# A change to a kernel

A Trainium2 kernel in raw Bass. Each change is traced through the code before it is run; then its result is given, and at the end why.

## The inputs

From the reference program:

~~~python
D_MODEL = 1024
BATCH = 1
SEQ = 512
DEPTH = 2
N_MIXERS = 2
N_SSD_LAYERS = (DEPTH + 1) // 2
N_HGRN_LAYERS = DEPTH // 2
SSD_EXPAND = 2
SSD_D_INNER = SSD_EXPAND * D_MODEL
SSD_HEAD_DIM = 64
SSD_N_HEADS = SSD_D_INNER // SSD_HEAD_DIM
SSD_N_GROUPS = 4
SSD_HEADS_PER_GROUP = SSD_N_HEADS // SSD_N_GROUPS
SSD_D_STATE = 128
SSD_CONV_WIDTH = 4
SSD_CHUNK = 128
SSD_BC_DIM = SSD_N_GROUPS * SSD_D_STATE
SSD_CONV_DIM = SSD_D_INNER + 2 * SSD_BC_DIM
SSD_IN_DIM = SSD_D_INNER + SSD_CONV_DIM + SSD_N_HEADS
HGRN_EXPAND = 128
HGRN_N_HEADS = D_MODEL // HGRN_EXPAND
HGRN_HEAD_V = D_MODEL // HGRN_N_HEADS
HGRN_CHUNK = 64
HGRN_IN_DIM = 4 * D_MODEL
D_FF = 4 * D_MODEL
PLE_DIM = 256
DEEPNORM_ALPHA = (2.0 * DEPTH) ** 0.25
DEEPNORM_BETA = (8.0 * DEPTH) ** -0.25
LN_EPS = 1e-5
RMS_EPS = 1e-5
DEPTH_2 = 1
N_MEM = 256
MIX_WIDTH = D_MODEL
MEM_HEADS = 4
MEM_WIDTH = MIX_WIDTH // 4
MEM_HEAD_DIM = MEM_WIDTH // MEM_HEADS
MAIN_WIDTH = MIX_WIDTH - MEM_WIDTH
MLA_HEADS = 12
def setup_inputs(seed=0):
    out = dict(first_inputs(seed))
    for name, value in second_inputs(seed + 1).items():
        if name != "x":
            out[name + "_2"] = value
    return out
def setup_inputs(seed=0):
    import zlib
    import numpy as np
    out = dict(_drawn_inputs(seed))
    spreads = {}
    factors = {'ssd_conv_b': 6.378,
     'ssd_d': 8.0,
     'ssd_norm_w': 8.0,
     'hgrn_norm_w': 8.0,
     'norm_g_l0_2': 8.0,
     'q_norm_g_l0_2': 8.0,
     'kv_norm_g_l0_2': 8.0,
     'mem_norm_g_l0_2': 8.0,
     'final_norm_g_2': 2.785}
    for name, (base, spread) in spreads.items():
        noise = np.random.default_rng([zlib.crc32(name.encode()), seed]).standard_normal(out[name].shape)
        drawn = base * np.exp(spread * noise) if base else spread * noise
        out[name] = __import__('jax').numpy.asarray(drawn.astype(out[name].dtype))
    for name, factor in factors.items():
        out[name] = (out[name] * factor).astype(out[name].dtype)
    return out
~~~

## The kernel

This version passes the check below. Parts that the changes do not touch are left out, as marked.

~~~python
from contextlib import ExitStack
import numpy as np
import concourse.bass as bass
from concourse import mybir
ALU = mybir.AluOpType
ACT = mybir.ActivationFunctionType
AX = mybir.AxisListType
F32 = mybir.dt.float32
I32 = mybir.dt.int32
F32R = mybir.dt.float32r
ds = bass.ds
P = 128
T = 512
NT = T // P
# ... lines 15 to 30 left out
S_HPG = S_HEADS // S_GROUPS
# ... lines 32 to 44 left out
Q_LORA, KV_LORA, ROPE = 384, 256, 32
HR = ROPE // 2
NOPE, V_HEAD = 64, 64
QK = NOPE + ROPE
# ... lines 49 to 51 left out
A_SCALE = 1.0 / float(np.sqrt(QK))
# ... lines 53 to 81 left out
class Banks:
    def __init__(self):
        self.before = [0] * 8
        self.table = {}
    def stage(self, stage, uses, turns=1):
# ... lines 87 to 93 left out
        for b in range(8):
            self.before[b] += per[b] * turns
    def at(self, stage, name, i=0):
# ... lines 97 to 100 left out
def build(nc, x, p, cst, par_a, par_b, w_ssd, w_dt, dt_bias, a_log, d_skip, w_ssd_out, w_hgrn, w_hgrn_out,
          ln_g, ln_b, w_mlp1, w_mlp2, w_gate, w_proj, mem, pos, w_mla, w_uq, w_ukv, w_mem, w_mla_out, fin_g, out):
    with ExitStack() as ctx:
# ... lines 104 to 234 left out
        q_tok = carve(NT, A_HEADS * QK)
        k_tok = carve(NT, A_HEADS * QK)
# ... lines 237 to 243 left out
        kT_hi, kT_lo = part("kT_hi", 18944, 2, T), part("kT_lo", 19968, 2, T)
# ... lines 245 to 247 left out
        hq, hk = [heads_flat[:, n * 2 * NT * QK:(n + 1) * 2 * NT * QK].rearrange("p (a t q) -> p a t q", a=2, t=NT) for n in range(2)]
# ... lines 249 to 257 left out
        turns = carve(NT, HR)
# ... lines 259 to 268 left out
        uq_hi, uq_lo = part("uq_hi", 4608, KQ, A_HEADS * QK), part("uq_lo", 8064, KQ, A_HEADS * QK)
# ... lines 270 to 282 left out
        bank_full = [sem(f"bank_full{b}") for b in range(8)]
# ... lines 284 to 297 left out
        def sig(name):
            if name not in named:
                named[name] = sem(name)
            return named[name]
# ... lines 302 to 313 left out
        def norm_banks(stage, first=4):
# ... lines 315 to 330 left out
        banks.stage("hgrn", [(n, b) for n, b in (("q", 0), ("f", 1), ("vg0", 2), ("vg1", 3))]
                    + [(("lev", n), 4 + n % 2) for n in range(LEVELS + 1)]
                    + [("kt", 6), (("st", 0), 7), (("st", 1), 6), (("st", 2), 7), ("o", 6), ("ot", 7)], H_HEADS)
# ... lines 334 to 351 left out
        def head_banks(name=lambda *n: n, turns=True, scores=True):
            return [(name("next_s", t), t) for t in range(NT) if scores] + ([(name("qt"), 5), (name("kt"), 4)] if turns else []) \
                + [(name("pt", t), 6 + t % 2) for t in range(NT)] + [(name("o"), 4)]
        for h in range(M_HEADS):
            banks.stage(f"mem{h}", head_banks(turns=h >= 2))
        banks.stage("heads", [u for par in range(2) for u in head_banks(lambda *n, par=par: (par,) + n)], A_HEADS // 2 - 1)
        banks.stage("last_head0", head_banks(turns=False))
        banks.stage("last_head1", head_banks(turns=False, scores=False))
# ... lines 360 to 373 left out
        def slot_of(stage, n=0):
# ... lines 375 to 381 left out
        def landed(pe, stage, n=0, i=0, per=0):
            u = unit0[stage] + n
            pe.wait_ge(units_landed[u % 2], LAND * (u // 2 + 1) + i * (LAND * (per // 2)))
        def wait_taken(eng, stage, name, i=0):
            b, n = banks.at(stage, name, i)
            eng.wait_ge(bank_free[b], n + 1)
        def wait_full(eng, stage, name, i=0):
# ... lines 389 to 391 left out
        def wait_filled_before(eng, stage, name, i=0):
# ... lines 393 to 399 left out
        def _(sp):
# ... lines 401 to 446 left out
            for dst, src in ((dbias, dt_bias), (aneg, a_log), (dskip, d_skip)):
                sp.dma_start(dst, src.partition_broadcast(P)).then_inc(ssd_small_in, 16)
# ... lines 449 to 488 left out
            def load_proj(stage, i):
                s, done = slot_free(stage)
                dst = s[:, 0:KP * D].rearrange("p (k n) -> p k n", k=KP)
                src = w_proj[i].rearrange("(k p) n -> p k n", p=P)
                for c in range(4):
                    sp.dma_start(dst[:, :, c * 256:(c + 1) * 256], src[:, :, c * 256:(c + 1) * 256]).then_inc(done, 16)
# ... lines 495 to 526 left out
            for name, w, nk, width in (("uq", w_uq, KQ, A_HEADS * QK), ("ukv", w_ukv, KKV, A_HEADS * 2 * NOPE)):
                s, done = slot_free(name)
                dst = s[:, 0:nk * width].rearrange("p (k n) -> p k n", k=nk)
                src = w.rearrange("(k p) n -> p k n", p=P)
                q = width // 4
                for c in range(4):
                    sp.dma_start(dst[:, :, c * q:(c + 1) * q], src[:, :, c * q:(c + 1) * q]).then_inc(done, 16)
# ... lines 534 to 540 left out
        def _(pe):
            def claim(stage, name, i=0):
                b, n = banks.at(stage, name, i)
                if not isinstance(n, int) or n > 0:
                    pe.wait_ge(bank_free[b], n)
                return b
            def turn(b, cols, src, kp=P, mp=P):
                return pe.transpose(psum[0:mp, b, cols:cols + kp], src, con[0:kp, C_ID:C_ID + kp])
            def turn_rows(stage, src, t, wait_sem, n, hs=range(2)):
                pe.wait_ge(wait_sem, n)
                for h in hs:
                    b = claim(stage, (t, h))
                    for c in range(4):
                        m = turn(b, c * P, src[:, t, (4 * h + c) * P:(4 * h + c + 1) * P])
# ... lines 555 to 574 left out
            for t in range(NT):
                pe.wait_ge(x_in[t], 16)
                for h in range(2):
                    b = claim("start", ("x", t, h))
                    for c in range(4):
                        m = turn(b, c * P, x_rows[:, t, (4 * h + c) * P:(4 * h + c + 1) * P])
# ... lines 581 to 591 left out
            turn(b, 0, s_par[0:A_ROWS, 0, :], A_ROWS).then_inc(bank_full[b], 1)
            b = claim("start", "par_b")
            turn(b, 0, s_par[0:B_ROWS, 1, :], B_ROWS).then_inc(bank_full[b], 1)
# ... lines 595 to 613 left out
            def y_turn(stage, g):
                for c in range(NT):
                    pe.wait_ge(sig("y_normed"), g * NT + c + 1)
                    b = claim(stage, ("yt", c))
                    for k in range(4):
                        m = turn(b, k * P, xr[:, c, k * P:(k + 1) * P])
                    m.then_inc(bank_full[b], 1)
            def ssd_group(g):
# ... lines 622 to 639 left out
                def x_turn(mm_):
                    pe.wait_ge(sig("conv_silu"), g * 6 + (3 + mm_))
                    b = claim(stage, ("xt", mm_))
                    for t in range(NT):
                        m = turn(b, t * P, cv[:, (mm_ + 2) % 3, t * P:(t + 1) * P])
# ... lines 645 to 680 left out
                for t in range(NT):
                    m = turn(b, t * P, BT[:, t * P:(t + 1) * P])
# ... lines 683 to 719 left out
            def turn_p():
                pe.wait_ge(p_in, 16 * DEPTH)
                for i in range(DEPTH):
                    for k in range(KP):
                        b = claim("p_turn", ("p", i, k))
                        for t in range(NT):
                            m = turn(b, t * P, s_p[i][:, t, k * P:(k + 1) * P])
# ... lines 727 to 932 left out
            def hgrn_turn(h):
                wait_taken(pe, "hgrn", "o", h)
                b = claim("hgrn", "ot", h)
                for c in range(NT):
                    m = turn(b, c * P, o_s[:, c, :])
# ... lines 938 to 942 left out
            def hgrn_core(par, i, first=False, last=False):
                h = 2 * i + par
                nxt = (1 - par, i + par)
                def turn_keys():
                    pe.wait_ge(sig("kend_ready"), h + 1)
                    b = claim("hgrn", "kt", h)
                    for c in range(NT):
                        m = turn(b, c * P, kend[:, c * P:(c + 1) * P])
# ... lines 951 to 975 left out
                wait_taken(pe, "hgrn", "kt", h)
# ... lines 977 to 1012 left out
            def mem_turn(m_):
                pe.wait_ge(sig("mem_normed"), m_ + 1)
                for h in range(2):
                    b = claim("memT", (m_, h))
                    for c in range(4):
                        m = turn(b, c * P, mem_tok[:, m_, (4 * h + c) * P:(4 * h + c + 1) * P])
                    m.then_inc(bank_full[b], 1)
            gate_tile(1, 1, 0)
            mem_turn(0)
            gate_tile(1, 1, 1)
            mem_turn(1)
            gate_tile(1, 1, 2)
            gate_tile(1, 1, 3)
            norms[0] += 1
            def mla_turn(t):
                turn_rows("norm_mla", rn, t, norm_ready, NT * 2 * DEPTH + t + 1)
            mla_turn(0)
            mla_turn(1)
            for m_ in range(MT):
                for h in range(2):
                    wait_taken(pe, "memT", (m_, h))
            landed(pe, "mem")
            w = as_k(slot_of("mem"))
            for c in range(2):
                b = claim("memkv", ("k", c))
                for k in range(KD):
                    m = pe.matmul(psum[:, b, 0:NMEM], w[:, k, c * P:(c + 1) * P], memT[:, k, :], **first_and_last(k, KD))
                    if c == 0 and k == 0:
                        m.then_inc(units_begun, 1)
                m.then_inc(bank_full[b], 1)
            mla_turn(2)
            for m_ in range(MT):
                b = claim("memkv", ("v", m_))
                for k in range(KD):
                    m = pe.matmul(psum[:, b, 0:MEM_W], memT[:, k, m_ * P:(m_ + 1) * P], w[:, k, MEM_W:2 * MEM_W],
                                  **first_and_last(k, KD))
                m.then_inc(bank_full[b], 1)
            mla_turn(3)
            def by_tokens(stage, n, width, name, **results):
                times_parts(stage, n, lambda t, k: (m_hi[:, k, t * P:(t + 1) * P], f_lo[:, k, t * P:(t + 1) * P],
                                                    w_hi[:, k, 0:width], w_lo[:, k, 0:width]),
                            lambda t: (stage, name(t)), width=width, **results)
            for t in range(NT):
                for h in range(2):
                    wait_taken(pe, "norm_mla", (t, h))
                by_tokens("cq", 0, Q_LORA, lambda t: t, cs=(t,), begins=t == 0, ends=t == NT - 1)
            for t in range(NT):
                by_tokens("ckv", 0, KV_LORA + ROPE, lambda t: t, cs=(t,), begins=t == 0, ends=t == NT - 1)
            times_parts("qm", 0, lambda c, k: (w_hi[:, k, c * P:(c + 1) * P], w_lo[:, k, c * P:(c + 1) * P], m_hi[:, k, :], f_lo[:, k, :]),
                        lambda c: ("qm", c), cs=range(2))
            def lora_turn(stage, name, src, nk, t):
                wait_taken(pe, name, t)
                b = claim(stage, t)
                for c in range(nk):
                    m = turn(b, c * P, src[:, t, c * P:(c + 1) * P])
                m.then_inc(bank_full[b], 1)
            lora_turn("loraq", "cq", cq_n, KQ, 0)
            lora_turn("loraq", "cq", cq_n, KQ, 1)
            by_tokens("mgate", 0, HALF, lambda t: (0, t))
            lora_turn("loraq", "cq", cq_n, KQ, 2)
            lora_turn("loraq", "cq", cq_n, KQ, 3)
            for t in range(NT):
                by_tokens("mgate", 1, HALF, lambda t: (1, t), cs=(t,), begins=t == 0, ends=t == NT - 1)
            for t in range(NT):
                lora_turn("lorakv", "ckv", ckv_n, KKV, t)
            def from_lora(stage, left, right, nk, cols, n, t):
                b = claim(stage, (n, t))
                tokens, taken = slice(t * P, (t + 1) * P), slice(n * cols, (n + 1) * cols)
                for k in range(nk):
                    if n == 0 and t == 0:
                        pe.wait_ge(sig(f"{stage}_low"), k + 1)
                    m = passes(psum[:, b, 0:cols], (left[0][:, k, tokens], left[1][:, k, tokens]),
                               (right[0][:, k, taken], right[1][:, k, taken]), k == 0, k == nk - 1)
                    if n == 0 and t == 0 and k == 0:
                        m.then_inc(units_begun, 1)
                m.then_inc(bank_full[b], 1)
            def q_rows(n, t):
                from_lora("uq", (cqT_hi, cqT_lo), (uq_hi, uq_lo), KQ, Q_LORA, n, t)
            def kv_rows(n, t):
                from_lora("ukv", (ckvT_hi, ckvT_lo), (ukv_hi, ukv_lo), KKV, HALF, n, t)
            def mem_scores(h, t, b):
                r0 = M_HEAD * (h % 2)
                return pe.matmul(psum[:, b, 0:NMEM], qmT[r0:r0 + M_HEAD, h // 2, t * P:(t + 1) * P],
                                 kmT[r0:r0 + M_HEAD, h // 2, :], start=True, stop=True)
            def main_scores(par, t, b):
# ... lines 1098 to 1110 stand in the diff
                        if next_scores:
                            bs = claim(stage, name("next_s", t), i)
                        else:
                            wait_taken(pe, before, ("next_s", t))
                        b = claim(stage, name("pt", t), i)
                        for c in range(nk):
# ... lines 1117 to 1125 stand in the diff
                        wait_taken(pe, stage, name("pt", t - 1), i)
                        b = claim(stage, name("o"), i) if t == 1 else banks.at(stage, name("o"))[0]
                        for c in range(nk):
                            m = pe.matmul(psum[:, b, (t - 1) * V_HEAD:t * V_HEAD], probT[:, (t - 1) % 2, c * P:(c + 1) * P],
                                          values(c), **first_and_last(c, nk))
                        m.then_inc(sig("tile_weighed") if t < NT else bank_full[b], 1)
            for t in range(NT):
                wait_taken(pe, "loraq", t)
            for n in range(3):
                for t in range(NT):
                    q_rows(n, t)
            for c in range(2):
                wait_taken(pe, "memkv", ("k", c))
                wait_taken(pe, "memkv", ("v", c))
                wait_taken(pe, "qm", c)
            for t in range(NT):
                b = claim("first_scores", ("next_s", t))
                mem_scores(0, t, b).then_inc(bank_full[b], 1)
            for t in range(NT):
                wait_taken(pe, "lorakv", t)
            for t in range(NT):
                kv_rows(0, t)
            for h in range(M_HEADS):
# ... lines 1149 to 1155 stand in the diff
                    h = 2 * i + par
# ... lines 1157 to 1163 stand in the diff
            for n in ("qt", "kt"):
                wait_taken(pe, "heads", (1, n), A_HEADS // 2 - 2)
            def branch_turn(k):
                pe.wait_ge(sig("branch_gated"), heads_in(k))
                b = claim("branchT", k)
                for t in range(NT):
                    m = turn(b, t * P, branch[:, t, k * P:(k + 1) * P])
                m.then_inc(bank_full[b], 1)
            def mla_out(h, t, ks):
                tokens = slice(t * P, (t + 1) * P)
                b = claim("mla_out", (h, t)) if ks[0] == out_slices[0] else banks.at("mla_out", (h, t))[0]
                for k in ks:
                    wait_taken(pe, "branchT", k)
                    if h == 0:
                        pe.wait_ge(sig("out_low"), KD)
                    elif t == 0:
                        pe.wait_ge(sig("out_low"), KD + out_slices.index(k) + 1)
                    m = passes(psum[:, b, :], (m_hi[:, k, tokens], branch_lo[:, k, tokens]),
                               (out_his[h][:, k, :], out_los[h][:, k, :]), k == out_slices[0], k == out_slices[-1])
                if ks[-1] == out_slices[-1]:
                    m.then_inc(bank_full[b], 1)
            def beside_first(t):
                if t < NT:
                    branch_turn(out_slices[t])
            def beside_last(t):
                if t < 3:
                    branch_turn(out_slices[4 + t])
                if t == 0:
                    mla_out(0, 0, (6, 7))
                    mla_out(0, 1, (6, 7))
                elif t == 1:
                    mla_out(0, 2, (6, 7))
                    mla_out(0, 0, (0,))
                    mla_out(0, 1, (0,))
                elif t == 2:
                    mla_out(0, 3, (6, 7, 0))
                    mla_out(0, 2, (0,))
                else:
                    for n in range(NT):
                        mla_out(0, n, (t - 2,))
            for par in range(2):
                h = A_HEADS - 2 + par
                weigh(f"last_head{par}", lambda *n: n, 0, NT, lambda c: v_tok[:, c, h * V_HEAD:(h + 1) * V_HEAD],
                      None if par else lambda t, b: main_scores(1, t, b), before="last_head0",
                      beside=beside_last if par else beside_first)
            for t in range(NT):
                mla_out(0, t, (3,))
            branch_turn(5)
            for t in range(NT):
                mla_out(0, t, (4,))
            for t in range(NT):
                mla_out(0, t, (5,))
            for t in range(NT):
                mla_out(1, t, out_slices)
        @block.scalar
        def _(act):
            def full(stage, name, i=0):
                return wait_full(act, stage, name, i)
            def turned_out(stage, t, gain=None, bias=None, name=lambda t, h: (t, h), half=0):
                b = full(stage, name(t, half))
                if gain is None:
                    act.copy(fT[:, 0:4, t * P:(t + 1) * P], by_block(psum[:, b, :])).then_inc(bank_free[b], 1)
                    return
                for c in range(4):
                    k = 4 * half + c
                    src, dst, g = psum[:, b, c * P:(c + 1) * P], fT[:, k, t * P:(t + 1) * P], col_b[:, gain + k:gain + k + 1]
                    if bias is None:
                        m = act.mul(dst, src, g)
                    else:
                        m = act.activation(dst, src, ACT.Identity, scale=g, bias=col_b[:, bias + k:bias + k + 1])
                m.then_inc(bank_free[b], 1)
            for t in range(NT):
                for h in range(2):
                    b = full("start", ("x", t, h))
                    act.copy(in_hi[:, 4 * h:4 * h + 4, t * P:(t + 1) * P], by_block(psum[:, b, :])).then_inc(sig("x_high"), 1)
                if t == NT - 2:
                    act.wait_ge(sig("wdt_in"), 16)
                    act.wait_ge(sig("wdt_cleared"), 1)
                    act.copy(wdt_hi[:, :, DT_ROW:P], wdt).then_inc(sig("wdt_high"), 1)
            def ssd_high(g, unit):
# ... lines 1244 to 1721 left out
            for k in range(KQ):
                act.mul(uq_hi[:, k, :], slot_of("uq")[:, k * (A_HEADS * QK):(k + 1) * (A_HEADS * QK)],
# ... lines 1724 to 1740 left out
            def kv_rows(n, t):
                b = full("ukv", (n, t))
                kv = psum[:, b, :].rearrange("p (h s d) -> p h s d", h=4, s=2)
                k4 = k_tok[:, t, n * 4 * QK:(n + 1) * 4 * QK].rearrange("p (h d) -> p h d", h=4)
# ... lines 1745 to 1747 left out
            def exp(nth, par, t, width, scale):
                act.wait_ge(sig("max_ready"), nth * NT + (t + 1))
                act.activation(prob[:, t % 2, 0:width], psum[:, t, 0:width], ACT.Exp, scale=scale,
                               bias=smx[:, par, 1, t:t + 1], accum_out=smx[:, par, 2, t:t + 1]).then_inc(bank_free[t], 1)
            def softmax(stage, name, i, nth, par, this, nxt, turns, beside=None):
                def prob_turned(t):
# ... lines 1754 to 1756 left out
                    else:
                        act.wait_ge(sig("tile_weighed"), nth * (NT - 1) + (t - 1))
# ... lines 1759 to 1763 left out
                if turns:
                    b = full(stage, name("kt"), i)
                    act.copy(kT_hi[0:QK, par, :], psum[0:QK, b, :]).then_inc(sig("head_high"), 1)
                exp(nth, par, 2, *this)
                if turns:
                    b = full(stage, name("qt"), i)
                    act.copy(qT_hi[0:QK, par, :], psum[0:QK, b, :]).then_inc(sig("head_high"), 1)
# ... lines 1771 to 1773 left out
                exp(nth, par, 3, *this)
                also(2)
                if nxt:
                    full(stage, name("pt", 2), i)
                    exp(nth + 1, 1 - par, 0, *nxt)
                prob_turned(3)
                also(3)
                if nxt:
                    exp(nth + 1, 1 - par, 1, *nxt)
# ... lines 1783 to 1802 left out
            def two_heads(i, beside=None):
                for par in range(2):
                    softmax("heads", lambda *n, par=par: (par,) + n, i, 2 * i + (par + M_HEADS), par, of_main, of_main, True,
# ... lines 1806 to 1820 left out
        def _(dve):
            def full(stage, name, i=0):
                return wait_full(dve, stage, name, i)
            def turned_out(stage, t, gain=None, bias=None, name=lambda t, h: (t, h)):
# ... lines 1825 to 1828 left out
                for c in range(4, 8):
                    src, dst = psum[:, b, (c - 4) * P:(c - 3) * P], fT[:, c, t * P:(t + 1) * P]
                    m = dve.tensor_scalar(dst, src, col_b[:, gain + c:gain + c + 1],
# ... lines 1832 to 1910 left out
            def ssd_group(g):
# ... lines 1912 to 1926 left out
                def x_dt(m):
                    wait_taken(dve, stage, ("xt", m))
                    dst = xdt[:, :, m * P:(m + 1) * P].rearrange("p t (h d) -> p t h d", h=2)
                    src = xr[:, :, m * P:(m + 1) * P].rearrange("p t (h d) -> p t h d", h=2)
                    h = g * S_HPG + 2 * m
                    dve.tensor_tensor(dst, src, dt_all[:, :, h:h + 2].unsqueeze(3)
                                      .broadcast_to([P, NT, 2, S_P]), ALU.mult).then_inc(sig("xdt_ready"), 1)
                heads = slice(g * S_HPG, (g + 1) * S_HPG)
# ... lines 1935 to 1968 left out
                for c in range(NT - 1):
                    if c:
                        dve.tensor_tensor(by_head(prev[:, c, :], S_HPG), by_head(prev[:, c - 1, :], S_HPG),
                                          edec[:, c, heads].unsqueeze(2).broadcast_to([P, S_HPG, S_P]), ALU.mult)
# ... lines 1973 to 1984 left out
                for c in range(NT):
# ... lines 1986 to 1989 left out
                    if c:
                        b = full(stage, ("yo", c))
                        dve.tensor_tensor(by_head(yoff, S_HPG), by_head(psum[:, b, :], S_HPG),
                                          ecs[:, c, heads].unsqueeze(2).broadcast_to([P, S_HPG, S_P]), ALU.mult)\
# ... lines 1994 to 2028 left out
            def half_stats(src, t, h):
                return dve.bn_stats(st6[:, t, h, :], src[:, h * HALF:(h + 1) * HALF])
            def stats(src, t, eps, centred, hs=range(2)):
                for h in hs:
                    half_stats(src, t, h)
# ... lines 2034 to 2040 left out
            def norm(t, src, dst, eps, centred, gain=None):
                n = NT * norms[0] + t + 1
                stats(src, t, eps, centred, hs=(1,)).then_inc(var_ready, 1)
# ... lines 2044 to 2046 left out
                if centred:
                    return dve.tensor_scalar(dst, src, mv[:, t, 0:1], ms[:, t, 2:3], ALU.subtract, ALU.mult)
                if gain is None:
                    return dve.tensor_scalar(dst, src, ms[:, t, 2:3], None, ALU.mult)
                return dve.scalar_tensor_tensor(dst, src, ms[:, t, 2:3], gain, ALU.mult, ALU.mult)
# ... lines 2052 to 2276 left out
            def head_core(par, h, first=False, splits=True, last=False):
                def keys_turned():
                    b = full("hgrn", "kt", h)
# ... lines 2280 to 2381 left out
            for dst, quarter in ((sinn, 0.0), (cosn, 0.25)):
                dve.tensor_scalar(turns, ang, 1.0 / TWO_PI, quarter, ALU.mult, ALU.add)
                dve.drain()
                dve.tensor_scalar(turns, turns, MAGIC, None, ALU.add)
                dve.drain()
                dve.tensor_scalar(turns, turns, -MAGIC, None, ALU.add)
                dve.drain()
                dve.scalar_tensor_tensor(dst, turns, -PI_A, ang, ALU.mult, ALU.add)
                dve.drain()
                dve.scalar_tensor_tensor(dst, turns, -PI_B, dst, ALU.mult, ALU.add)
                dve.drain()
                dve.scalar_tensor_tensor(dst, turns, -PI_C, dst, ALU.mult, ALU.add)
# ... lines 2394 to 2414 left out
                dve.bn_aggr(r[:, 6:8], r[:, 0:6])
                dve.drain()
                dve.scalar_tensor_tensor(r[:, 7:8], r[:, 6:7], r[:, 6:7], r[:, 7:8], ALU.mult, ALU.add)
                dve.drain()
                dve.tensor_scalar(r[:, 8:9], r[:, 7:8], EPS, None, ALU.add).then_inc(sig(f"{name}_ms"), 1)
                if s:
                    m = rotate(psum[:, b, width:width + HR], psum[:, b, width + HR:width + ROPE],
                               krope[:, t, 0:HR], krope[:, t, HR:ROPE], cosn[:, t, :], sinn[:, t, :], HR)
                    m.then_inc(sig("krope_ready"), 1)
                dve.wait_ge(sig(f"{name}_root"), t + 1)
                dve.reciprocal(r[:, 10:11], r[:, 9:10])
                dve.drain()
                dve.tensor_scalar(dst[:, t, :], psum[:, b, 0:width], r[:, 10:11], None, ALU.mult).then_inc(bank_free[b], 1)
            def lora_low(stage, hi, lo, nk, t):
                dve.wait_ge(sig(f"{stage}_high"), t + 1)
                b = banks.at(stage, t)[0]
                tokens = slice(t * P, (t + 1) * P)
                dve.tensor_tensor(lo[:, :, tokens], by_block(psum[:, b, 0:nk * P], nk), hi[:, :, tokens].bitcast(F32),
                                  ALU.subtract).then_inc(bank_free[b], 1)
            def unit_low(name, hi, lo, nk, width, gain):
                for k in range(nk):
                    dve.wait_ge(sig(f"{name}_high"), k + 1)
                    dve.scalar_tensor_tensor(lo[:, k, :], slot_of(name)[:, k * width:(k + 1) * width], col_b[:, gain + k:gain + k + 1],
                                             hi[:, k, :].bitcast(F32), ALU.mult, ALU.subtract).then_inc(sig(f"{name}_low"), 1)
            for t in range(3):
                lora_rows("cq", 0, Q_LORA, cq_n, t)
            gained_low("ckv", 0, KV_LORA + ROPE)
            lora_rows("cq", 0, Q_LORA, cq_n, 3)
            dve.wait_ge(sig("trig_ready"), 1)
            for t in range(3):
                lora_rows("ckv", 1, KV_LORA, ckv_n, t)
            gained_low("qm", 0, MEM_W)
            lora_rows("ckv", 1, KV_LORA, ckv_n, 3)
            gained_low("mgate", 0, HALF, range(KD - 1))
            lora_low("loraq", cqT_hi, cqT_lo, KQ, 0)
            lora_low("loraq", cqT_hi, cqT_lo, KQ, 1)
            gained_low("mgate", 0, HALF, (KD - 1,))
            gained_low("mgate", 1, HALF, range(KD - 1))
            lora_low("loraq", cqT_hi, cqT_lo, KQ, 2)
            lora_low("loraq", cqT_hi, cqT_lo, KQ, 3)
            gained_low("mgate", 1, HALF, (KD - 1,))
            def kv_rows(n, t):
                b = full("ukv", (n, t))
                kv = psum[:, b, :].rearrange("p (h s d) -> p h s d", h=4, s=2)
                k4 = k_tok[:, t, n * 4 * QK:(n + 1) * 4 * QK].rearrange("p (h d) -> p h d", h=4)
                dve.tensor_copy(k4[:, :, 0:NOPE], kv[:, :, 0, :])
                dve.tensor_copy(v_tok[:, t, n * 256:(n + 1) * 256].rearrange("p (h d) -> p h d", h=4), kv[:, :, 1, :])\
                    .then_inc(bank_free[b], 1)
            def rope_rows(n, t):
                wait_taken(dve, "uq", (n, t))
                q3 = q_tok[:, t, n * Q_LORA:(n + 1) * Q_LORA].rearrange("p (h d) -> p h d", h=4)
                x1, x2 = q3[:, :, NOPE:NOPE + HR], q3[:, :, NOPE + HR:QK]
                bc = [v[:, t, :].unsqueeze(1).broadcast_to([P, 4, HR]) for v in (cosn, sinn)]
                rotate(x1, x2, x1, x2, bc[0], bc[1], 4 * HR).then_inc(sig("q_roped"), 1)
                dve.drain()
            unit_low("uq", uq_hi, uq_lo, KQ, A_HEADS * QK, B_QG)
            for t in range(NT):
                lora_low("lorakv", ckvT_hi, ckvT_lo, KKV, t)
            for t in range(NT):
                rope_rows(0, t)
            unit_low("ukv", ukv_hi, ukv_lo, KKV, A_HEADS * 2 * NOPE, B_KG)
            for n in range(1, 3):
                for t in range(NT):
                    rope_rows(n, t)
            def row_max(stage, name, i, par, t, width, scale):
                b = full(stage, name("next_s", t), i)
                dve.tensor_reduce(smx[:, par, 0, t:t + 1], psum[:, b, 0:width], AX.X, ALU.max)
                dve.drain()
                dve.tensor_scalar(smx[:, par, 1, t:t + 1], smx[:, par, 0, t:t + 1], -scale, None, ALU.mult)\
                    .then_inc(sig("max_ready"), 1)
            def softmax(stage, name, i, nth, par, width, nxt, turns, col, beside=None):
                def prob_turned(t):
                    b = full(stage, name("pt", t), i)
                    weighed = nth * (NT - 1) + (0 if t == 0 else t - 1)
                    if not isinstance(weighed, int) or weighed > 0:
                        dve.wait_ge(sig("tile_weighed"), weighed)
                    dve.tensor_copy(probT[:, t % 2, 0:width], psum[:, b, 0:width]).then_inc(bank_free[b], 1)
                prob_turned(0)
                def head_low(which, nth_high, hi, lo):
                    b = banks.at(stage, name(which), i)[0]
# ... lines 2495 to 2505 stand in the diff
                        prob_turned(2)
                        if turns:
                            head_low("qt", 2, qT_hi, qT_lo)
                b = full(stage, name("o"), i)
                dve.reciprocal(smx[:, par, 3, :], smx[:, par, 2, :])
                dve.drain()
                dve.tensor_tensor(branch[:, :, col], psum[:, b, 0:NT * V_HEAD].rearrange("p (t d) -> p t d", t=NT),
                                  smx[:, par, 3, :].unsqueeze(2).broadcast_to([P, NT, V_HEAD]), ALU.mult)\
                    .then_inc(bank_free[b], 1)
            of_mem, of_main = (NMEM, M_SCALE), (T, A_SCALE)
            for t in range(NT):
                row_max("first_scores", lambda *n: n, 0, 0, t, *of_mem)
            kv_rows(0, 0)
            kv_rows(0, 2)
            def out_low(h, k):
                dve.wait_ge(sig("out_high"), KD * h + out_slices.index(k) + 1)
                dve.tensor_tensor(out_los[h][:, k, :], as_k(slot_of("mla_out", h))[:, k, :], out_his[h][:, k, :].bitcast(F32),
                                  ALU.subtract).then_inc(sig("out_low"), 1)
            def branch_low(k):
                dve.wait_ge(sig("branch_high"), out_slices.index(k) + 1)
                b = banks.at("branchT", k)[0]
                dve.tensor_tensor(branch_lo[:, k, :], psum[:, b, :], m_hi[:, k, :].bitcast(F32), ALU.subtract).then_inc(bank_free[b], 1)
            def beside_mem(h):
                def beside(t):
                    if h >= 2 and t < 2:
                        out_low(0, out_slices[2 * (h - 2) + t])
                    elif h < 2 and t % 2 == 0:
                        kv_rows(1 + h, t)
                return beside
            for h in range(M_HEADS):
                c0 = A_HEADS * V_HEAD + h * V_HEAD
                softmax(f"mem{h}", lambda *n: n, 0, h, h % 2, NMEM, of_mem if h + 1 < M_HEADS else of_main, h >= 2,
                        slice(c0, c0 + V_HEAD), beside_mem(h))
            def two_heads(i, beside=None):
                for par in range(2):
                    first = i * (2 * V_HEAD) + par * V_HEAD
                    softmax("heads", lambda *n, par=par: (par,) + n, i, 2 * i + (par + M_HEADS), par, T, of_main, True,
                            slice(first, first + V_HEAD) if isinstance(first, int) else ds(first, V_HEAD),
                            beside and beside(M_HEADS + par))
            two_heads(0, beside_mem)
            with dve.Fori(0, A_HEADS // 2 - 2) as i:
                two_heads(i + 1)
            dve.wait_ge(sig("head_rows"), A_HEADS)
            for par in range(2):
                h = A_HEADS - 2 + par
                softmax(f"last_head{par}", lambda *n: n, 0, M_HEADS + h, par, T, None if par else of_main, False,
                        slice(h * V_HEAD, (h + 1) * V_HEAD),
                        lambda t: branch_low(out_slices[4 * par + t]) if t < 4 - par else None)
            branch_low(5)
            for k in out_slices:
                out_low(1, k)
            dve.wait_ge(gb_in, 16 * 9)
            for h in range(NHALF):
                dve.drain()
                for t in range(NT):
                    if h == 1:
                        half_stats(rn[:, t, :], t, 0)
                    b = full("mla_out", (h, t))
                    cols = slice(h * HALF, (h + 1) * HALF)
                    dve.tensor_tensor(rn[:, t, cols], res[:, t, cols], psum[:, b, :], ALU.add).then_inc(bank_free[b], 1)
                    if h == 1:
                        dve.drain()
                        norm(t, rn[:, t, :], res[:, t, :], EPS, False, gb[:, 0, :]).then_inc(sig("out_ready"), 1)
        @block.gpsimd
        def _(pool):
            pool.wait_ge(ssd_small_in, 48)
            pool.wait_ge(sig("decays"), 1)
            with pool.Fori(0, S_GROUPS) as g:
                for m in range(4):
                    pool.wait_ge(sig("xdt_ready"), g * 4 + (m + 1))
                    def heads(ap):
                        return ap[:, :, m * P:(m + 1) * P].rearrange("p t (h d) -> p t h d", h=2)
                    pool.tensor_tensor(heads(xw), heads(xdt), decay_end[:, :, ds(g * S_HPG + 2 * m, 2)].unsqueeze(3)
                                       .broadcast_to([P, NT, 2, S_P]), ALU.mult).then_inc(sig("xw_ready"), 1)
                    pool.tensor_tensor(heads(xr), heads(xr), dskip[:, ds(g * S_HPG + 2 * m, 2)].unsqueeze(1).unsqueeze(3)
                                       .broadcast_to([P, NT, 2, S_P]), ALU.mult).then_inc(sig("xD_ready"), 1)
            def load_gb(n, g, b=None):
                pool.dma_start(gb[:, 0, :], g.partition_broadcast(P)).then_inc(gb_in, 16)
                if b is not None:
                    pool.dma_start(gb[:, 1, :], b.partition_broadcast(P)).then_inc(gb_in, 16)
# ... lines 2586 to 2614 left out
            for t in range(NT):
                pool.wait_ge(sig("krope_ready"), t + 1)
                k3 = k_tok[:, t, :].rearrange("p (h d) -> p h d", h=A_HEADS)
                pool.tensor_copy(k3[:, :, NOPE:QK], krope[:, t, :].unsqueeze(1).broadcast_to([P, A_HEADS, ROPE]))\
# ... lines 2619 to 2623 left out
            def head_rows(par, h):
                cols = slice(h * QK, (h + 1) * QK) if isinstance(h, int) else ds(h * QK, QK)
                pool.tensor_copy(hq[:, par, :, :], q_tok[:, :, cols]).then_inc(sig("hq_copied"), 1)
                pool.tensor_copy(hk[:, par, :, :], k_tok[:, :, cols]).then_inc(sig("head_rows"), 1)
# ... lines 2628 to 2631 left out
            head_rows(0, 0)
            head_rows(1, 1)
# ... lines 2634 to 2636 left out
            for h in range(M_HEADS):
                if h >= 2:
                    wait_full(pool, f"mem{h}", ("kt",))
                    head_rows(h % 2, h)
# ... lines 2641 to 2646 left out
            with pool.Fori(0, A_HEADS // 2 - 2) as i:
                for par in range(2):
                    wait_full(pool, "heads", (par, "kt"), i)
                    head_rows(par, 2 * i + (par + 4))
                    gated("heads", (par, "o"), i, ds(i * (2 * V_HEAD) + par * V_HEAD, V_HEAD))
            for h in range(A_HEADS - 4, A_HEADS):
                col = slice(h * V_HEAD, (h + 1) * V_HEAD)
                if h < A_HEADS - 2:
                    gated("heads", (h % 2, "o"), A_HEADS // 2 - 2, col)
# ... lines 2656 to 2681 left out
~~~

## The check

Each version is built for the chip and then run in the instruction-level simulator with its race detector on. The run must end, and the outputs must be finite and agree with the reference within bounds. A version can fail by a data race, a semaphore race, a deadlock, NaN or inf, wrong values, a read of memory that it has not written, or a refusal by the build. The simulator fills memory that was never written with NaN and refuses most reads of bytes that still belong to an earlier tile.

## Change 1, to the kernel above

~~~diff
--- before.py
+++ after.py
@@ -1098,13 +1098,14 @@
                 tokens = slice(t * P, (t + 1) * P)
                 return passes(psum[:, b, :], (qT_hi[0:QK, par, tokens], qT_lo[0:QK, par, tokens]),
                               (kT_hi[0:QK, par, :], kT_lo[0:QK, par, :]), True, True)
-            def turn_head(stage, name, i, par, nth):
-                pe.wait_ge(sig("head_rows"), nth + 1)
-                for src, n in ((hq, "qt"), (hk, "kt")):
-                    b = claim(stage, name(n), i)
-                    for t in range(NT):
-                        m = turn(b, t * P, src[:, par, t, :], P, QK)
-                    m.then_inc(bank_full[b], 1)
+            def turn_head(stage, name, i, par, nth, n):
+                if n == "qt":
+                    pe.wait_ge(sig("head_rows"), nth + 1)
+                src = hq if n == "qt" else hk
+                b = claim(stage, name(n), i)
+                for t in range(NT):
+                    m = turn(b, t * P, src[:, par, t, :], P, QK)
+                m.then_inc(bank_full[b], 1)
             def weigh(stage, name, i, nk, values, next_scores=None, turn_next=None, before=None, beside=None):
                 for t in range(NT + 1):
                     if t < NT:
@@ -1117,9 +1118,11 @@
                             m = turn(b, c * P, prob[:, t % 2, c * P:(c + 1) * P])
                         m.then_inc(bank_full[b], 1)
                         if t == 0 and turn_next:
-                            turn_next()
+                            turn_next("qt")
                         if next_scores:
                             next_scores(t, bs).then_inc(bank_full[bs], 1)
+                        if t == 0 and turn_next:
+                            turn_next("kt")
                     if beside:
                         beside(t)
                     if t > 0:
@@ -1149,7 +1152,7 @@
                 stage = f"mem{h}"
                 weigh(stage, lambda *n: n, 0, MT, lambda c: v_mem[:, c, h * M_HEAD:(h + 1) * M_HEAD],
                       (lambda t, b: mem_scores(h + 1, t, b)) if h + 1 < M_HEADS else (lambda t, b: main_scores(0, t, b)),
-                      (lambda: turn_head(stage, lambda n: (n,), 0, h - 2, h - 2)) if h >= 2 else None,
+                      (lambda n: turn_head(stage, lambda n: (n,), 0, h - 2, h - 2, n)) if h >= 2 else None,
                       beside=None if h >= 2 else lambda t: kv_rows(1 + h, t) if t < NT else None)
             def two_heads(i):
                 for par in range(2):
@@ -1157,7 +1160,7 @@
                     weigh("heads", lambda *n: (par,) + n, i, NT,
                           lambda c: v_tok[:, c, ds(h * V_HEAD, V_HEAD) if not isinstance(h, int) else slice(h * V_HEAD, (h + 1) * V_HEAD)],
                           lambda t, b: main_scores(1 - par, t, b),
-                          lambda: turn_head("heads", lambda n: (par, n), i, par, h + 2))
+                          lambda n: turn_head("heads", lambda n: (par, n), i, par, h + 2, n))
             two_heads(0)
             with pe.Fori(0, A_HEADS // 2 - 2) as i:
                 two_heads(i + 1)
@@ -2495,11 +2498,11 @@
                     dve.wait_ge(sig("head_high"), 2 * (nth - 2) + nth_high)
                     dve.tensor_tensor(lo[0:QK, par, :], psum[0:QK, b, :], hi[0:QK, par, :].bitcast(F32), ALU.subtract)\
                         .then_inc(bank_free[b], 1)
-                if turns:
-                    head_low("kt", 1, kT_hi, kT_lo)
                 for t in range(NT):
                     if nxt:
                         row_max(stage, name, i, 1 - par, t, *nxt)
+                    if turns and t == 0:
+                        head_low("kt", 1, kT_hi, kT_lo)
                     if beside:
                         beside(t)
                     if t == 1:
~~~

### Trace

1. Hunks.
 - `turn_head` takes `n` and turns one of `hq`→"qt" or `hk`→"kt". The `head_rows` wait stays only in the "qt" call.
 - `weigh` at t = 0: "qt" is turned, then `next_scores(0)` goes to bank 0, then "kt" is turned.
 - The two lambdas (mem stages with h >= 2, and `two_heads`) pass `n` through.
 - DVE `softmax`: `head_low("kt", ...)` moves from before the loop to after `row_max(..., 0, ...)` inside it. It touches bank 4, `head_high`, `kT_lo` and `bank_free[4]`.

2. Banks and counts. `head_banks` gives next_s t → bank t, qt → 5, kt → 4, pt t → 6 + t%2, o → 4. The new PE order for one head is claim 0, claim 6, turn prob, claim 5 and turn q, score into 0, claim 4 and turn k, then t = 1: claim 1, claim 7, score, claim 4 for "o". Within bank 4 the order is still kt then o. Bank 5 holds only qt here, and bank 0 only next_s. No pair within a bank is swapped, so each `n` from `banks.at` still names the same use.

3. Does `next_scores(0)` now read `kT` of parity 1-par before it is finished? Formerly both claims stood ahead of it. Take `heads`, i = 0, par = 0: `main_scores(1, 0, b)` reads `qT_*[1]` and `kT_*[1]`, turned in mem3.
 - For q: `claim(stage, name("qt"))` is still ahead of the score. It waits on `bank_free[5]` for mem3's qt, which DVE increments at the write of `qT_lo`, after its `dve.wait_ge(sig("head_high"), 2 * (nth - 2) + 2)`. That covers `qT_hi` and `qT_lo`.
 - For k: mem3's own `claim(stage, name("o"), i) if t == 1` on bank 4 waits until mem3's kt is freed. That increment sits on the `kT_lo` write, after `head_high` + 1. PE passed that wait a whole head earlier.
 Both halves are ordered. Had the q claim moved as well, this would have been open.

4. The same question on other trips.
 - mem2: the next scores are `mem_scores(3, ...)`, which read `qmT` and `kmT`; the turned tiles play no part.
 - mem3: `main_scores(0, ...)` reads parity 0, turned in mem2. The qt claim in mem3 waits for mem2's qt, and the "o" claim in mem2 covered its kt.
 - Fori middle trip, i = 2, par = 1: it reads parity 0, turned in the (0, ...) half of the same trip; its qt is covered by this claim of bank 5, its kt by the (0,"o") claim.
 - Fori, par = 0: it reads parity 1 from the previous trip's second half, with the same two waits.
 - last_head0: no turns, but `for n in ("qt", "kt"): wait_taken(pe, "heads", (1, n), A_HEADS // 2 - 2)` stands ahead.

5. Can ACT overwrite `kT_hi[par]` while scores still read it? The current head's scores, parity par, were issued in the previous `weigh`. ACT copies after `full(stage, name("kt"), i)`, whose increment rides on the last k transpose. The Trainium skill, on TensorE, states that MATMULs start and complete in program order, so the earlier scores are complete. The score now placed between the turns reads 1-par, another slice. For `qT_hi` the same holds through bank 5 full.

6. Is a rewrite of `hq` or `hk` by Pool still held off? Pool waits `wait_full(pool, "heads", (par, "kt"), i)` and then copies both `hq` and `hk`. This rests on kt being turned after qt, which is kept; in-order completion makes the q transposes finished too. On the reading side, `head_rows` is waited on in the "qt" call, and the "kt" call follows on the same queue. `head_rows` rides on the `hk` copy. The `hq` copy is issued just before by the same engine, on the same partitions; its relation to the wait is as it was.

7. DVE order. After `prob_turned(0)` DVE waits for next_s 0 full. PE supplies that before kt and needs bank 0 (freed by this head's `exp(..., 0)`, run in the preceding softmax), pt0, bank 5 and `head_rows`. None of these waits on this head's kt low. Then `head_low` waits `head_high`; ACT's copy needs kt full, whose claim on bank 4 needs the previous "o" taken, the last act of DVE's previous softmax. No cycle arises.

8. Does PE need kt freed before it gives DVE something? At t = 1 PE issues pt1 and score 1, then waits for pt0 taken (DVE did that first), then claims "o" on bank 4, needing kt low. DVE reaches kt low after `row_max` 0 only, before it needs score 1. Had the low come after `row_max` of t = 2, PE would stall at "o" first; it comes at t = 0, so the chain drains.

9. ACT side. The kt copy precedes `exp(nth, par, 2, *this)`, which needs `max_ready` nth*4+3, counted in the previous softmax. `head_high` counts kt first and qt second, matching `nth_high` 1 and 2. ACT's lines 1754 to 1763 and 1771 to 1773 are partly left out; the printed wait there is on `tile_weighed`. `tile_weighed` for this head needs "o", thus kt low, thus the kt copy. The copy of prob 1 waits for the fill of bank 4 before this head's "o", which is kt, and the kt copy has already waited for that, so it does not hang on this.

10. `smx` hazard: `row_max` 0 writes `smx[:, 1-par, 0:2, 0]` slightly sooner. The last ACT reader of that bias is `exp(nth-1, 1-par, 0)`, before `exp(nth, par, 0)` in ACT's queue, and the latter freed bank 0, which PE claimed before the score DVE waits for. DVE's own reads of rows 2 and 3 lie in the previous softmax, and `row_max` 0 writes neither row. `head_low` reads none of `smx`, so no missing drain appears around it; it reads PSUM bank 4 and `kT_hi` after a semaphore.

11. Bank collisions: score 0 writes bank 0 while ACT or DVE may use 4, 5, 6; the k transposes write bank 4 while DVE reads bank 0. Different banks throughout, each entered by a claim. `next_s` starts its group with `True, True`, in its own bank.

12. Python binding: the outer `lambda n` passes its `n` as the last argument, and the inner `lambda n` is a name mapper with its own `n`. `name(n)` gives ("qt",) or (par, "qt"). `h`, `par` and `stage` are read during the call inside the same trip. `turn_next` is called only in `weigh`.

13. Weighing: the riskiest new access is score 0 reading `kT_hi/kT_lo[1-par]` ahead of the kt claim. It is closed by the previous head's `claim(stage, name("o"), i) if t == 1` on bank 4, with q closed by the qt claim still ahead. The counts agree and no wait cycle was found. What remains is the unseen ACT lines. The forecast is a pass.

Verdict before the run: it passes the check (chance of passing: 93 in 100).

### Result

The version passed the check. It also gave the right result on a Trainium2 chip.

## Why change 1 passed

A near version failed with a data race:

~~~text
RaceCondition: Single-core race (core 0)
READ(qT_lo_77) without proper synchronization with prior op WRITE(qT_lo_77) which is DVE instruction #1779, but this READ is only synchronized with DVE instructions through #1778.
Prior Instruction I-15289 : DVE TensorTensor wait:S[head_high]>=2 out=[dt.float32r@qT_lo_77_set:[[1024, 96], [1, 512]]] in=[dt.float32@psum_set+2560:[[4096, 96], [1, 512]], dt.float32@qT_hi_76_set:[[1024, 96], [1, 512]]] op=AluOpType.subtract  update:S[bank_free5]++1
[cut]
~~~

From that version to this one (the hunks that bear on the fault; 2 others are left out):

~~~diff
--- before.py
+++ after.py
@@ -1099,11 +1099,12 @@
                 return passes(psum[:, b, :], (qT_hi[0:QK, par, tokens], qT_lo[0:QK, par, tokens]),
                               (kT_hi[0:QK, par, :], kT_lo[0:QK, par, :]), True, True)
-            def turn_head(stage, name, i, par, nth):
-                pe.wait_ge(sig("head_rows"), nth + 1)
-                for src, n in ((hq, "qt"), (hk, "kt")):
-                    b = claim(stage, name(n), i)
-                    for t in range(NT):
-                        m = turn(b, t * P, src[:, par, t, :], P, QK)
-                    m.then_inc(bank_full[b], 1)
+            def turn_head(stage, name, i, par, nth, n):
+                if n == "qt":
+                    pe.wait_ge(sig("head_rows"), nth + 1)
+                src = hq if n == "qt" else hk
+                b = claim(stage, name(n), i)
+                for t in range(NT):
+                    m = turn(b, t * P, src[:, par, t, :], P, QK)
+                m.then_inc(bank_full[b], 1)
             def weigh(stage, name, i, nk, values, next_scores=None, turn_next=None, before=None, beside=None):
                 for t in range(NT + 1):
@@ -1117,8 +1118,10 @@
                             m = turn(b, c * P, prob[:, t % 2, c * P:(c + 1) * P])
                         m.then_inc(bank_full[b], 1)
+                        if t == 0 and turn_next:
+                            turn_next("qt")
                         if next_scores:
                             next_scores(t, bs).then_inc(bank_full[bs], 1)
                         if t == 0 and turn_next:
-                            turn_next()
+                            turn_next("kt")
                     if beside:
                         beside(t)
~~~

The weak place is the score for t = 0, which now runs before the "kt" turn. In `mem3`, `main_scores(0, t, b)` reads `qT_lo[0]`, which DVE writes in `mem2` as it frees bank 5. PE orders itself behind that write only through the bank 5 claim in `turn_next("qt")`, where `claim` does `pe.wait_ge(bank_free[b], n)`. That call stays ahead of `next_scores(t, bs)`. The k half needs no claim there: `claim(stage, name("o"), i) if t == 1` in `mem2` already waited for bank 4, which the `kT_lo` write frees.

The near version called `next_scores` first and both turns after. Its message names the write: psum offset 2560 = 5 × 512 is bank 5, `head_high>=2` is the q low at nth = 2 (`mem2`), and the update is `bank_free5`. The read is ordered only through DVE #1778, one short of #1779. The message does not print the reader; it is likely the t = 0 score in `mem3`. The rule, that a PE read needs a wait covering DVE's write, comes from the message and the code.

The DVE move is safe as well: `head_low("kt", ...)` at t = 0 still precedes `row_max` 1, and the score for t = 0 does not wait for it.

The trace in hindsight. The forecast was right. Step 3 decided it: the qt claim covers `qT_hi` and `qT_lo`, and the earlier "o" claim covers `kT`. Its remark that moving the q claim as well would leave the read open is what the near version's message shows. Step 4 carries this to `mem3`, the likely place of the reported read. Steps 7 and 8 close the wait cycle, and the completed run agrees. Step 9 rested partly on ACT lines left out; the pass settles that doubt for this run.

To carry over. When a read is moved ahead of a bank claim on the same engine, check whether that claim was also the only wait ordering the read behind another engine's write of an SBUF buffer. Check each operand separately, since here q needed the claim and k was covered by an earlier one.
